# A change to a kernel

A Trainium2 kernel in raw Bass. Each change is traced through the code before it is run; then its result is given, and at the end why.

## The inputs

From the reference program:

~~~python
D_MODEL = 1024
BATCH = 1
SEQ = 1024
DEPTH = 1
MEM_LEN = 256
RW_HEADS = 8
RW_HEAD_DIM = 64
RW_WIDTH = RW_HEADS * RW_HEAD_DIM
DECAY_LORA = 64
AAA_LORA = 64
GATE_LORA = 128
RW_COLS = 3 * RW_WIDTH + DECAY_LORA + AAA_LORA + GATE_LORA
GN_EPS = 64e-5
ML_HEADS = 4
ML_HEAD_DIM = 128
ML_WIDTH = ML_HEADS * ML_HEAD_DIM
ML_CONV = 4
ML_CHUNK = 64
ML_COLS = 4 * ML_WIDTH + 2 * ML_HEADS
ML_NORM_EPS = 1e-6
IN_COLS = RW_COLS + ML_COLS + 2 * D_MODEL
D_FF = 2816
FFN_HALF = 0.5
XA_HEADS = 4
XA_HEAD_DIM = D_MODEL // XA_HEADS
NORM_EPS = 1e-5
kernel_name = "hybrid_rwkv7_mlstm_macaron_memxattn"
~~~

The reference program's inputs, by name, type and shape:

~~~text
x: float32 [1, 1024, 1024]
mem: float32 [1, 256, 1024]
ffn1_norm: float32 [1, 1024]
ffn1_w_gate: float32 [1, 1024, 2816]
ffn1_w_up: float32 [1, 1024, 2816]
ffn1_w_down: float32 [1, 2816, 1024]
mix_norm: float32 [1, 1024]
w_in: float32 [1, 1024, 5896]
rw_mu: float32 [1, 1792]
rw_w0: float32 [1, 512]
rw_w2: float32 [1, 64, 512]
rw_a0: float32 [1, 512]
rw_a2: float32 [1, 64, 512]
rw_g2: float32 [1, 128, 512]
rw_k_k: float32 [1, 512]
rw_k_a: float32 [1, 512]
rw_r_k: float32 [1, 8, 64]
rw_gn_w: float32 [1, 512]
rw_gn_b: float32 [1, 512]
ml_conv_w: float32 [1, 4, 1024]
ml_conv_b: float32 [1, 1024]
ml_i_b: float32 [1, 4]
ml_f_b: float32 [1, 4]
ml_norm: float32 [1, 512]
w_up_rw: float32 [1, 512, 1024]
w_up_ml: float32 [1, 512, 1024]
w_out: float32 [1, 1024, 1024]
xa_norm: float32 [1, 1024]
mem_norm: float32 [1, 1024]
xa_wq: float32 [1, 1024, 1024]
xa_wkv: float32 [1, 1024, 2048]
xa_wo: float32 [1, 1024, 1024]
ffn2_norm: float32 [1, 1024]
ffn2_w_gate: float32 [1, 1024, 2816]
ffn2_w_up: float32 [1, 1024, 2816]
ffn2_w_down: float32 [1, 2816, 1024]
final_norm: float32 [1024]
~~~

## The kernel

This version passes the check below. Parts that the changes do not touch are left out, as marked.

~~~python
from contextlib import ExitStack, nullcontext
import numpy as np
import concourse.bass as bass
from concourse import mybir
P = 128
D = 1024
T = 1024
KD = D // P
HALF = 512
NHALF = T // HALF
MEM = 256
FF = 2816
FFC = FF // P
FFK = FFC // 2
PLAIN = 3
FAST = FFC - PLAIN
PLAIN_AT = (1, 45)
SEG = 128
NSEG = T // SEG
NH = 8
HD = 64
RC = 4
MH = 4
XH = 4
# ... lines 25 to 33 left out
XA_SCALE = (D // XH) ** -0.5
# ... lines 35 to 39 left out
AX_X = mybir.AxisListType.X
# ... lines 41 to 44 left out
C_RSC = C_SEL + MH * P
# ... lines 46 to 57 left out
class Steps:
    def __init__(self, sem, names):
        self.sem, self.names, self.n = sem, names, len(names)
        self.where = {name: k + 1 for k, name in enumerate(names)}
        self.next = 0
        assert len(self.where) == self.n
    def sig(self, name):
        assert self.names[self.next % self.n] == name, (name, self.names[self.next % self.n])
        self.next += 1
        return self.sem, 1
    def at(self, name, it):
        return self.sem, (it + 1) * self.n + self.where[name]
L_PE, L_ACT, L_POOL = ["lora"], ["th", "ad", "tw", "ta", "gt"], ["kkr", "sq"]
N_PE, N_ACT, N_DVE = ["ss"], ["lnn", "rinv"], ["ssc", "n1", "n2", "rin", "kk"]
# ... lines 72 to 86 left out
B_DVE = ["dS", "S", "yc", "ve", "g1", "g2", "g3"]
B_POOL = ["bvb", "ysq", "y1", "y2", "y3", "y4"]
M_PE = ["kT", "vT", "S", "num", "dC", "yT"]
M_ACT = ["E", "nm", "ktok", "vtok", "D", "lnv", "rsv"]
M_DVE = ["qe", "P", "dneg", "dmax", "rec", "hm", "st", "C", "mv", "g1", "g2", "g3", "yn", "y1"]
M_POOL = ["arg", "kw", "dec"]
PROD = ["P1", "P6", "P5", "P2", "P7", "P3"]
# ... lines 94 to 100 stand in the diff
ROWS_END = ROWS_SEQ + 17
def layer_kernel(nc, a, out):
    ctx = ExitStack()
    sems = {}
    def sem(name):
        if name not in sems:
            sems[name] = ctx.enter_context(nc.semaphore(name))
        return sems[name]
# ... lines 109 to 116 left out
    k_d = dram("k_d", [KD, P, MEM])
    v_d = dram("v_d", [KD // 2, P, 2, MEM])
# ... lines 119 to 121 left out
    def place(group, after, name, shape, dt=F32):
        at = top.get(group, top[after] if after else base)
# ... lines 124 to 132 left out
    mx = nc.alloc_sbuf_tensor_at("mx", [P, 4 * XH], F32, offset=top["small"] - 128)
    raw = place("common", "small", "raw", [P, 2, KD * P])
    whi = place("common", "small", "whi", [P, 2, KD * P], F32R)
    wlo = place("common", "small", "wlo", [P, 2, KD * P], F32R)
    hhi = place("common", "small", "hhi", [P, KD, T], F32R)
    hlo = place("common", "small", "hlo", [P, KD, T], F32R)
    xT = place("x", "common", "xT", [P, KD, T])
    ahi = place("ffn", "x", "ahi", [P, KD, T], F32R)
    alo = place("ffn", "x", "alo", [P, KD, T], F32R)
# ... lines 142 to 174 left out
    def inside(first, byte, name, shape, dt=F32):
        at = top[first] + byte
# ... lines 177 to 232 left out
    assert top["mix"] <= memq_at
    top["mix"] = memq_at
    kk, ksq = mix("kk"), mix("ksq")
    assert top["mix"] <= memq_at + 4 * 4 * MEM
    zm = mix("zm", block(ML_UNITS))
    Eb, Pb, kw, atok, mktok, hm = (mix(n) for n in ("Eb", "Pb", "kw", "atok", "mktok", "hm"))
    assert top["mix"] <= end // 64 * 64 - 4 * 4096
# ... lines 240 to 242 left out
    assert top["mix"] <= edge
# ... lines 244 to 246 left out
    assert top["x"] + 12 * ROW <= end // 64 * 64 - 7 * 4096
# ... lines 248 to 250 left out
    mo = place("merge", "common", "mo", [P, 2, T])
    def in_h(byte, name, shape, dt=F32):
        assert byte + int(np.prod(shape[1:])) * 4 <= 2 * KD * ROW
        return nc.alloc_sbuf_tensor_at(name, shape, dt, offset=h_at + byte)
    KB = 1024
# ... lines 256 to 262 stand in the diff
    G = [nc.alloc_psum_tensor(f"G{n}", [P, NHALF, HALF], F32) for n in range(4)]
    def flat(ap):
        return ap.rearrange("p a b -> p (a b)")
    def con(col, n=P, rows=P):
        return cst[0:rows, col:col + n]
# ... lines 268 to 272 left out
    credit = 64
# ... lines 274 to 278 left out
    kv_in = sem("kv_in")
# ... lines 280 to 288 left out
    unit_used = sem("unit_used")
    act_free = sem("act_free")
# ... lines 291 to 304 left out
    st_pe, st_act, st_dve = (Steps(sem(n), x) for n, x in (("st_pe", PROD), ("st_act", ["s1", "s5", "silu"]), ("st_dve", ST_DVE)))
    wh_act = Steps(sem("wh_act"), [f"h{n}" for n in range(1, 8)])
    wl_pool = Steps(sem("wl_pool"), WL_POOL)
    xs_act = Steps(sem("xs_act"), ["x0", "x1"])
    t_act = Steps(sem("t_act"), ["h1", "h3", "h2", "h4"])
    t_dve = Steps(sem("t_dve"), T_DVE)
    d_act, d_dve = Steps(sem("d_act"), ["hi"]), Steps(sem("d_dve"), ["lo"])
    e_pe, e_act = Steps(sem("e_pe"), ["h0", "r", "rr"]), Steps(sem("e_act"), ["g0", "g1", "q0", "q1", "r"])
    e_dve, e_pool = Steps(sem("e_dve"), ["x0", "x1"]), Steps(sem("e_pool"), ["f0", "f1"])
    dn_pe, dn_dve = Steps(sem("dn_pe"), ["o0", "o1", "o2"]), Steps(sem("dn_dve"), ["o0", "o1", "o2", "o3"])
    nsq_act = Steps(sem("nsq_act"), ["sq0", "sq1"])
    nsq_dve = Steps(sem("nsq_dve"), ["add0", "add1"])
    nh_act = Steps(sem("nh_act"), ["c0", "c1"])
    nh_dve = Steps(sem("nh_dve"), ["l0", "l1"])
    mh_act = Steps(sem("mh_act"), ["c0", "c1"])
    mh_dve = Steps(sem("mh_dve"), ["h0", "h1", "l0", "l1"])
    rp_dve = Steps(sem("rp_dve"), [f"{x}{r}" for r in range(2) for x in "sdm"])
    cv_dve = Steps(sem("cv_dve"), [f"{x}{r}" for r in range(2) for x in ("s", "t0", "t1", "t2", "t3")])
    gt_dve = sem("gt_dve")
    sp_act = Steps(sem("sp_act"), ["c0", "c1"])
    sp_dve = Steps(sem("sp_dve"), ["l0", "l1"])
    sg_in = [sem("sg_in0"), sem("sg_in1")]
    mg_act = Steps(sem("mg_act"), ["h0", "h1"])
    mg_dve = Steps(sem("mg_dve"), ["p0", "q0", "mo0", "l0", "p1", "q1", "mo1", "l1"])
    n_pe, n_act, n_dve = (Steps(sem(n), x) for n, x in (("n_pe", N_PE), ("n_act", N_ACT), ("n_dve", N_DVE)))
    l_pe, l_act, l_pool = (Steps(sem(n), x) for n, x in (("l_pe", L_PE), ("l_act", L_ACT), ("l_pool", L_POOL)))
    f_pe, f_act, f_dve, f_pool = (Steps(sem(n), x) for n, x in (
        ("f_pe", F_PE), ("f_act", F_ACT), ("f_dve", F_DVE), ("f_pool", F_POOL)))
    b_pe, b_act, b_dve, b_pool = (Steps(sem(n), x) for n, x in (
        ("b_pe", B_PE), ("b_act", B_ACT), ("b_dve", B_DVE), ("b_pool", B_POOL)))
# ... lines 335 to 344 stand in the diff
    MIX_FREE = 1
    LAST = NSEG - 1
    stream = []
    for f in (1, 2):
        if f == 2:
# ... lines 350 to 353 left out
    def runs():
        u = 0
        for names, n, tiles, first in stream:
            yield names, n, tiles, first, u
# ... lines 358 to 372 left out
    def barrier(eng, c):
        c.phase += 1
        eng.drain().then_inc(phase_end, 1)
        eng.wait_ge(phase_end, 3 * c.phase)
    def loop(eng, n):
        return eng.Fori(0, n) if n > 1 else nullcontext(0)
    def pipelined(eng, iteration, ahead=None):
        if ahead:
            ahead(0)
            iteration(0, True, False)
            with eng.Fori(1, NSEG - 1) as i:
                iteration(i, True, True)
            iteration(NSEG - 1, True, True, more=False)
        else:
            iteration(0, True, False)
            with eng.Fori(1, NSEG) as i:
                iteration(i, True, True)
        iteration(NSEG, False, True)
# ... lines 391 to 406 left out
    def bank_act(n):
        return G[n % 2]
    def bank_dve(n):
        return G[2 + n % 2]
    @block.sync
    def _(sp):
        def segment(ap, i):
            return ap.rearrange("u p t -> p u t")[:, :, bass.ds(i * SEG, SEG)]
        def iteration(i, front, back):
            if front and back:
                sp.wait_ge(*f_dve.at("bv", i - 1))
                sp.wait_ge(*f_act.at("vtok", i - 1))
                sp.wait_ge(*f_pool.at("rho", i - 1))
                sp.dma_start(zs[:], segment(zrw_d, i)).then_inc(zs_in, 16)
            if front:
                sp.wait_ge(*m_act.at("D", i - 1))
                cols = bass.ds(i * SEG, SEG)
                sp.dma_start(ab[:], rows_d[0:2, :, cols].unsqueeze(0).to_broadcast([P, 2, MH, SEG])).then_inc(rows_in, 16)
# ... lines 425 to 479 left out
        def ffn_down(name, u0, load):
            last, lo = c.fast + FAST - 1, c.ffn * 2 * FFK
# ... lines 482 to 506 left out
        for names, n, tiles, first, u0 in runs():
# ... lines 508 to 529 left out
    def _(pool):
# ... lines 531 to 535 left out
        tt = nc.gpsimd.tensor_tensor
# ... lines 537 to 551 left out
        def iteration(i, front, back, more=True):
            F, B, M = f_pool, b_pool, m_pool
# ... lines 554 to 642 left out
        for names, n, tiles, first, u0 in runs():
            w, total = tiles * P, n * len(names)
            def split(k, u, turn, behind=2, hi=None, lo=None):
                hi = whi[:, k, 0:w] if hi is None else hi
                lo = wlo[:, k, 0:w] if lo is None else lo
                pool.wait_ge(unit_used, u + (credit + 1 - behind))
# ... lines 649 to 651 left out
                pool.wait_ge(hi_made, u + (credit + 1))
                nc.gpsimd.tensor_tensor(lo, raw[:, k, 0:w], hi.bitcast(F32), ALU.subtract).then_inc(split_made, 1)
            def gates_and_memory(i, behind):
                for r in range(len(names)):
# ... lines 656 to 658 left out
                    hi, lo = (xhi, xlo) if r % 2 else (whi, wlo)
# ... lines 660 to 692 left out
            if names == ["up"]:
                pipelined(pool, iteration, first_keys)
# ... lines 695 to 706 left out
    def _(pe):
        c = Count()
        pe.sem_inc(unit_used, credit)
        for s in PE_STEPS:
            pe.sem_inc(s.sem, s.n)
        pe.sem_inc(st_pe.sem, 2 * st_pe.n)
        def tile3(dst, k, t, hi, lo, start, stop, wh=whi, wl=wlo):
            wh, wl = wh[:, k, t * P:(t + 1) * P], wl[:, k, t * P:(t + 1) * P]
# ... lines 715 to 721 stand in the diff
                    for h in range(NHALF):
                        cols = slice(h * HALF, (h + 1) * HALF)
                        last = tile3(bank[:, h, :], k, t, hi[:, n, cols], lo[:, n, cols], n == 0, n == len(tiles) - 1,
                                     wh, wl)
# ... lines 726 to 731 stand in the diff
        def unit_ready(u):
            pe.wait_ge(split_made, u + (credit + 1))
        def act_bank(n):
            pe.wait_ge(act_free, n + (credit - 1))
        def dve_bank(n):
            pe.wait_ge(dve_free, n + (credit - 1))
        def pairs(n, first, body):
            if first:
                body(0, True)
                with pe.Fori(1, n // 2) as i:
                    body(i, False)
# ... lines 743 to 749 stand in the diff
                    (act_bank if by == "act" else dve_bank)(i * 2 + (count + r))
# ... lines 751 to 760 stand in the diff
            c.norms += 1
            pe.wait_ge(*nsq_dve.at("add1", c.sq - 1))
            pe.wait_ge(consts_in, CONSTS * 16)
            dve_bank(c.dve)
            cols = min(width, HALF)
            for h in range(width // cols):
                last = nc.tensor.matmul(bank_dve(c.dve)[:, h, 0:cols], con(C_ONES), acc[:, h * cols:(h + 1) * cols],
# ... lines 768 to 772 left out
        def fast_pair(q, s, k, held):
# ... lines 774 to 776 left out
            def block(n, dst, hi, lo, start):
                wh, wl = slots[n]
                for t in range(4):
                    cols = slice(t * P, (t + 1) * P)
                    nc.tensor.matmul(dst, wh[:, cols], hi[:, t, :], start=start and t == 0, stop=False, skip_group_check=True)
                    nc.tensor.matmul(dst, wh[:, cols], lo[:, t, :], start=False, stop=False, skip_group_check=True)
                    last = nc.tensor.matmul(dst, wl[:, cols], hi[:, t, :], start=False, stop=t == 3, skip_group_check=True)
# ... lines 784 to 788 left out
            pe.wait_ge(*st_dve.at("g0", it - 2))
# ... lines 790 to 809 left out
            block(6, d_, T4[:, :, HALF:T], T4[:, :, 0:HALF], True).then_inc(unit_used, 2)
        def down():
            lo = c.ffn * 2 * FFK
            def part(bank, v, u, kt, h, start, stop, wh, wl):
                cols = slice(h * HALF, (h + 1) * HALF)
                def at(o):
                    return tile3(bank[:, h, :], u, kt * 4 + o, dh[v % 2][:, kt, cols], dl[v % 2][:, kt, cols], start, stop, wh, wl)
                return at
            def ready(v, at):
                unit_ready(at + c.unit)
                pe.wait_ge(*d_dve.at("lo", at + lo))
            def by_tile(v, at, start=False, stop=False, free=None):
# ... lines 822 to 830 left out
                last.then_inc(unit_used, 1)
# ... lines 832 to 848 left out
            def column(o, h, v):
                wh, wl = (whz, wlz) if v == 20 else (whl, wll)
# ... lines 851 to 898 left out
        def first(i):
# ... lines 900 to 910 left out
        def iteration(i, front, back, more=True):
            F, B, M = f_pe, b_pe, m_pe
            j = i - 1
            g0, g1, g2, m0, m1 = G[0], G[1], G[2], G[3][:, 0, :], G[3][:, 1, :]
            heads = [(e * RC + r, e, r, slice(e * HD, (e + 1) * HD)) for r in range(RC) for e in range(2)]
# ... lines 916 to 1049 left out
            for n in range(1, LEVELS):
# ... lines 1051 to 1065 left out
                pe.wait_ge(*f_act.at(f"Tc{n}b", i))
                four(g0, 1, Tr, lambda n: Wr[:, n, :]).then_inc(*F.sig(f"E{n}b"))
# ... lines 1068 to 1075 left out
            gram(kap, alpha, G[3]).then_inc(*F.sig("B"))
            if not back:
                stay_awake(g0[:, 0, :], 4)
            pe.wait_ge(*f_act.at("Tc", i))
            pe.wait_ge(*f_dve.at("Q", i))
            eight(g0, Tr, Qr).then_inc(*F.sig("UQ"))
# ... lines 1082 to 1096 left out
        def merge():
# ... lines 1098 to 1107 left out
            pe.wait_ge(*b_act.at("Un", LAST))
# ... lines 1109 to 1115 left out
            half(bank_dve(c.dve + 1), 0, 0, output_chunk, uhi, ulo).then_inc(unit_used, 1)
            half(bank_act(c.act), k, 0).then_inc(unit_used, 1)
            with pe.Fori(1, KD // 2) as i:
                for r in range(2):
# ... lines 1120 to 1127 left out
                    last.then_inc(unit_used, 1)
            c.advance(unit=KD, act=KD, dve=KD)
        def gates_and_memory(first, n, part):
            with loop(pe, n) as i:
                for r in range(2):
# ... lines 1133 to 1135 left out
                    product(bank_act(c.act + r), s, range(KD), hhi, hlo).then_inc(unit_used, 1)
                    if part == "keys":
                        dve_bank(i * 2 + (c.dve + r))
                        unit_ready(i * 4 + kv)
                        bank = bank_dve(c.dve + r)
                        for t in range(KD):
                            last = tile3(bank[:, 0, 0:MEM], s, t, memhi[:, t, :], memlo[:, t, :], t == 0, t == KD - 1,
                                         xhi, xlo)
                    else:
                        bank = bank_dve(c.dve)
                        if r == 0:
                            dve_bank(i + c.dve)
                        unit_ready(i * 4 + kv)
                        for m in range(2):
                            rows, dst = slice(m * P, (m + 1) * P), bank[:, m, 0:MEM]
                            for t in range(RC):
                                h, l = memhi[:, r * RC + t, rows], memlo[:, r * RC + t, rows]
                                wh, wl = xhi[:, s, t * MEM:(t + 1) * MEM], xlo[:, s, t * MEM:(t + 1) * MEM]
                                nc.tensor.matmul(dst, h, wh, start=r == 0 and t == 0, stop=False)
                                nc.tensor.matmul(dst, h, wl, start=False, stop=False)
# ... lines 1156 to 1192 stand in the diff
        gemm(ML_UNITS - RC, "act")
        norm(memr[:, 2, :], MEM)
        gemm(RC, "act")
        gemm(1, "act")
        pe.wait_ge(*mh_dve.at("l1", 3))
        gates_and_memory(0, RC, "keys")
        for n in range(RC):
            gates_and_memory(RC + n, 1, "values")
        barrier(pe, c)
        pipelined(pe, iteration, first)
        merge()
        def merged_chunk(t):
            pe.wait_ge(*mg_dve.at(f"l{t % 2}", t // 2))
# ... lines 1206 to 1215 stand in the diff
            pe.wait_ge(*e_act.at(f"q{h}", -1))
            for j in range(h * 4, h * 4 + 4):
                cols = slice(j * P, (j + 1) * P)
                nc.tensor.matmul(G[0][:, 0, j:j + 1], nt_b[:, cols], con(C_ONES, 1), start=True, stop=False)
                last = nc.tensor.matmul(G[0][:, 0, j:j + 1], nsq[:, 1, cols], con(C_ONES, 1), start=False, stop=True)
# ... lines 1221 to 1223 left out
        for bank, name in ((G[1], "r"), (G[2], "rr")):
            for j in range(KD):
                last = nc.tensor.matmul(bank[:, j // 4, j % 4 * P:(j % 4 + 1) * P],
# ... lines 1227 to 1229 left out
    def _(act):
# ... lines 1231 to 1236 left out
        act.sem_inc(act_free, credit)
# ... lines 1238 to 1246 left out
        def output_ready(u):
            act.wait_ge(unit_used, u + (credit + 1))
        def split_chunks(gain, hi, ready, park=False):
# ... lines 1250 to 1253 left out
        def split_chunk(k, gain, hi, park):
# ... lines 1255 to 1257 left out
            if gain:
                activation(hi[:, k, :], x_, ACT.Copy, scale=v1(gain, k)).then_inc(*nh_act.sig(f"c{k % 2}"))
            act.wait_ge(*nsq_dve.at(f"add{k % 2}", c.sq + k // 2 - 1))
            activation(nsq[:, k % 2, :], x_, ACT.Square).then_inc(*nsq_act.sig(f"sq{k % 2}"))
# ... lines 1262 to 1264 left out
        def residual(gain, hi, park=False):
            def ready(k):
                act.wait_ge(dve_free, c.dve + k + 1 + credit)
            split_chunks(gain, hi, ready, park)
            c.advance(unit=KD, dve=KD)
        def norm_root(ms, r):
# ... lines 1271 to 1275 left out
            activation(r, r, ACT.Exp, scale=-0.5).then_inc(norm_r, 1)
            c.advance(norms=1, dve=1)
        def mem_squares():
            act.wait_ge(mem_in, 16)
            for k in range(KD):
                act.wait_ge(*nsq_dve.at(f"add{k % 2}", c.sq + k // 2 - 1))
                activation(memq[:, k % 2, :], memx[:, k, :], ACT.Square).then_inc(*nsq_act.sig(f"sq{k % 2}"))
            c.sq += 4
        def mem_norm():
            norm_root(memr[:, 0, :], memr[:, 1, :])
            for k in range(KD):
                act.wait_ge(*mh_dve.at(f"h{k % 2}", k // 2))
                activation(memhi[:, k, :], memh[:, k % 2, :], ACT.Copy).then_inc(*mh_act.sig(f"c{k % 2}"))
        def weight_hi(q, s, n, k):
# ... lines 1290 to 1304 left out
            else:
                act.wait_ge(unit_used, q * 2 + (c.unit + credit))
# ... lines 1307 to 1319 left out
        def fast_pair(q, s, k, more=True, down=None):
# ... lines 1321 to 1344 left out
        def ffn(own, gain, hi, nms, park=False):
# ... lines 1346 to 1369 left out
            first = c.unit + 2 * FAST
# ... lines 1371 to 1402 left out
            if c.ffn:
                act.wait_ge(*nsq_dve.at("add1", c.sq + 2))
                for h in range(NHALF):
                    cols = slice(h * HALF, (h + 1) * HALF)
# ... lines 1407 to 1494 left out
        def key_roots(i):
# ... lines 1496 to 1498 left out
            activation(flat(rinv[:]), flat(rinv[:]), ACT.Exp, scale=-0.5,
                       bias=cst[:, C_RSC:C_RSC + 1]).then_inc(*n_act.sig("rinv"))
# ... lines 1501 to 1506 left out
        def first(i):
# ... lines 1508 to 1510 left out
        def ahead(i, gate=True):
            act.wait_ge(*l_pe.at("lora", i))
            for r in range(RC):
                last = activation(dec[:, r, 1:DEC], G[1][:, 0, r * P:(r + 1) * P], ACT.Tanh, scale=0.5,
                                  bias=hw0[:, r:r + 1])
            last.then_inc(*l_act.sig("tw"))
            for r in range(RC):
                last = activation(ga[:, r, :], G[1][:, 1, r * P:(r + 1) * P], ACT.Tanh, scale=0.5,
                                  bias=hw0[:, RC + r:RC + r + 1])
# ... lines 1520 to 1522 left out
        def iteration(i, front, back, more=True):
            F, B, M = f_act, b_act, m_act
            j = i - 1
            g0, g1, g2, m0, m1 = G[0], G[1], G[2], G[3][:, 0, :], G[3][:, 1, :]
# ... lines 1527 to 1538 left out
            if back:
                act.wait_ge(*b_pe.at("U", j))
                activation(Un[:].rearrange("p (e r) v -> p e (r v)", e=2), G[3][:, :, 0:RC * HD], ACT.Copy,
                           scale=-1.0).then_inc(*B.sig("Un"))
# ... lines 1543 to 1550 left out
            if front:
                for name, dst, src in (("a", atok, g0[:, 0, :]), ("v", vtok, g1[:, 1, :]), ("k", ktok, g1[:, 0, :]),
# ... lines 1553 to 1556 left out
                    activation(flat(dst[:]), src, ACT.Copy).then_inc(*F.sig(f"{name}tok"))
                act.wait_ge(*m_pe.at("kT", i))
                activation(flat(mktok[:]), m0, ACT.Copy).then_inc(*M.sig("ktok"))
                act.wait_ge(*m_pe.at("vT", i))
                activation(mvx[:, :, 0:SEG], m1.rearrange("p (h v) -> p h v", h=MH), ACT.Copy).then_inc(*M.sig("vtok"))
# ... lines 1562 to 1567 left out
            def output_root():
# ... lines 1569 to 1571 left out
                activation(flat(yrs[:]), flat(yrs[:]), ACT.Exp, scale=-0.5).then_inc(*B.sig("rsv"))
# ... lines 1573 to 1578 left out
            for e, x in enumerate(SETS):
                act.wait_ge(*f_dve.at(f"A{x}", i))
                activation(half(Ar, e), half(Am, e), ACT.Copy).then_inc(*F.sig(f"Ar{x}"))
            for n in range(1, LEVELS):
                for e, x in enumerate(SETS):
                    act.wait_ge(*f_pe.at(f"W{n}{x}", i))
                    activation(half(Wr, e), g1[:, e, :], ACT.Copy).then_inc(*F.sig(f"Wc{n}{x}"))
                    act.wait_ge(*f_pe.at(f"V{n}{x}", i))
                    activation(half(Tr, e), g2[:, e, :], ACT.Copy).then_inc(*F.sig(f"Tc{n}{x}"))
                if n == 1 and back:
                    output_root()
                if n == 3:
                    act.wait_ge(*m_dve.at("mv", i))
                    activation(mrs[:], mmv[:, :, 1], ACT.Ln, bias=cst[:, C_EPS:C_EPS + 1]).then_inc(*M.sig("lnv"))
                    act.wait_ge(*M.at("lnv", i))
                    activation(mrs[:], mrs[:], ACT.Exp, scale=-0.5).then_inc(*M.sig("rsv"))
# ... lines 1595 to 1600 left out
            activation(flat(Tr[:]), flat(g2[:]), ACT.Copy).then_inc(*F.sig("Tc"))
# ... lines 1602 to 1604 left out
            activation(flat(W1m[:]), g2[:, 1, :], ACT.Copy).then_inc(*F.sig("W1c"))
            if back:
                act.wait_ge(*b_pool.at("y4", j))
            activation(flat(gout[:]), g2[:, 0, :], ACT.Copy).then_inc(*F.sig("gev"))
            act.wait_ge(*f_pe.at("Z", i))
            activation(flat(Zm[:]), g0[:, 0, :], ACT.Copy).then_inc(*F.sig("Zc"))
            if more:
                ahead_gate(i + 1)
        def mlstm_rows():
# ... lines 1614 to 1616 left out
            activation(nrow[:], arow[:], ACT.Exp, scale=-1.0).then_inc(act_seq, 1)
            act.wait_ge(act_seq, c.seq + 2)
            activation(nrow[:], nrow[:], ACT.Ln, bias=1.0).then_inc(act_seq, 1)
            c.seq += 3
        def split_output(n):
            activation(yhi[:, (n + RC) % KD, :], yres[:, n, :], ACT.Copy).then_inc(*sp_act.sig(f"c{n % 2}"))
# ... lines 1623 to 1629 left out
        def merge():
# ... lines 1631 to 1633 left out
            def chunks(i, more):
                for r in range(2):
                    act.wait_ge(*mg_dve.at(f"mo{r}", i))
                    activation(hhi[:, i * 2 + r, :], mo[:, r, :], ACT.Copy).then_inc(*mg_act.sig(f"h{r}"))
                    if more:
                        load_gates(i + 1, r)
            with act.Fori(0, KD // 2 - 1) as i:
# ... lines 1641 to 1668 stand in the diff
            act.wait_ge(xc_in[k], 16)
        split_chunks("ffn1_norm", hhi, x_loaded)
        ffn("ffn1_norm", "mix_norm", hhi, nms_a[:], park=True)
        norm_root(nms_e[:], nrm[:])
        act.dma_start(memx[:], a["mem"]).then_inc(mem_in, 16)
        project_rw()
        project_ml()
        barrier(act, c)
        pipelined(act, iteration, first)
        merge()
        act.wait_ge(unit_used, c.unit + credit)
        for k in range(KD):
            act.dma_start(xT[:, k, :], x_park[:, k, :]).then_inc(xc_in[k], 16)
        residual("xa_norm", ahi)
        norm_root(nms_b[:], nrx[:])
        for r in range(2):
            act.wait_ge(kv_out[r], (RC + RC // 2 + 1) * 16)
        act.dma_start(kTx[:], k_d.rearrange("k p m -> p k m")).then_inc(kv_in, 16)
# ... lines 1687 to 1696 stand in the diff
        activation(fin[:, 1], fin[:, 0], ACT.Ln).then_inc(act_seq, 1)
        c.seq += 1
        act.wait_ge(act_seq, c.seq)
        activation(fin[:, 1], fin[:, 1], ACT.Exp, scale=-0.5).then_inc(norm_r, 1)
        act.wait_ge(*e_pe.at("rr", -1))
        activation(nrx[:], flat(G[2][:]), ACT.Copy).then_inc(*e_act.sig("r"))
# ... lines 1703 to 1710 left out
    def _(dve):
        c = Count()
        dve.sem_inc(dve_free, credit)
# ... lines 1714 to 1716 left out
        tt, ts, stt = nc.vector.tensor_tensor, nc.vector.tensor_scalar, nc.vector.scalar_tensor_tensor
# ... lines 1718 to 1721 left out
        def output_ready(u):
            dve.wait_ge(unit_used, u + (credit + 1))
        def add_squares(k, sq, t):
            n, it = k % 2, c.sq + k // 2
            dve.wait_ge(*nsq_act.at(f"sq{n}", it))
            dve.wait_ge(*(nsq_dve.at("add0", it) if n else nsq_dve.at("add1", it - 1)))
            tt(t, t, sq[:, n, :], ALU.add).then_inc(*nsq_dve.sig(f"add{n}"))
        def split_chunk(k, gain, hi, lo, t):
            if gain:
                dve.wait_ge(*nh_act.at(f"c{k % 2}", c.norm + k // 2))
# ... lines 1732 to 1741 left out
        def residual(scale, gain, hi, lo, t, loaded=None):
            def ready(k):
# ... lines 1744 to 1747 left out
                stt(x_, flat(bank_dve(c.dve + k)[:]), scale, x_, ALU.mult, ALU.add).then_inc(dve_free, 1)
                dve.wait_ge(dve_free, c.dve + k + 1 + credit)
# ... lines 1750 to 1767 left out
        def mem_norm():
            ms, r, t = (memr[:, n, :] for n in range(3))
            norm_root(MEM, ms, r, t)
            for k in range(KD):
# ... lines 1772 to 1774 left out
                if n:
                    for m in range(2):
                        dve.wait_ge(*mh_act.at(f"c{m}", k // 2))
                        tt(memlo[:, k - 1 + m, :], memh[:, m, :], memhi[:, k - 1 + m, :].bitcast(F32),
                           ALU.subtract).then_inc(*mh_dve.sig(f"l{m}"))
        def tile_sums(t):
# ... lines 1781 to 1783 left out
            lo = {1: T1[:, 1, t], 2: T2[:, 1, t], 3: T3[:, 1, t], 4: T4[:, t, 0:HALF]}
            f = {1: D1[:, t], 2: D2[:, t], 3: D3[:, t], 4: x11}
            dve.wait_ge(*xs_act.at("x1", it))
# ... lines 1787 to 1998 left out
        def iteration(i, front, back, more=True):
            F, B, M = f_dve, b_dve, m_dve
            j = i - 1
            g0, g1, g2, m0, m1 = G[0], G[1], G[2], G[3][:, 0, :], G[3][:, 1, :]
# ... lines 2003 to 2086 left out
            def first(e):
# ... lines 2088 to 2111 left out
            for n in range(1, LEVELS):
# ... lines 2113 to 2138 left out
                if n == 2:
# ... lines 2140 to 2145 left out
                    tt(CN4, CN4, pairs_of(G[3]), ALU.add).then_inc(*M.sig("C"))
# ... lines 2147 to 2151 left out
                if n == 3:
                    dve.wait_ge(*m_act.at("rsv", i))
                    stt(mnw[:], mrs[:], -0.5, mrs[:], ALU.mult, ALU.mult).then_inc(*M.sig("g1"))
                    dve.wait_ge(*M.at("g1", i))
                    stt(mnw[:], mmv[:, :, 1], ML_EPS, mnw[:], ALU.add, ALU.mult).then_inc(*M.sig("g2"))
                    dve.wait_ge(*M.at("g2", i))
                    stt(mrs[:], mnw[:], 1.5, mrs[:], ALU.add, ALU.mult).then_inc(*M.sig("g3"))
                    dve.wait_ge(*M.at("g3", i))
# ... lines 2160 to 2162 left out
                if n == 4:
# ... lines 2164 to 2167 left out
                    tt(yres[:, 0:RC, bass.ds(i * SEG, SEG)], three(m0), zm[:, 12:16, :], ALU.mult).then_inc(*M.sig("y1"))
# ... lines 2169 to 2173 left out
            tt(Qr[:], copies(C_ID), three(flat(g1[:])), ALU.subtract).then_inc(*F.sig("Q"))
# ... lines 2175 to 2180 left out
            tt(flat(Uf[:]), flat(Ur[:]).bitcast(F32), flat(g0[:]), ALU.add).then_inc(*F.sig("Uf"))
# ... lines 2182 to 2190 left out
        def mlstm_rows():
            for n in range(NSEG):
                cols = slice(n * SEG, (n + 1) * SEG)
# ... lines 2194 to 2199 left out
            step(tt(erow[:, SEG:T].rearrange("p (n t) -> p n t", n=NSEG - 1),
                    arow[:, SEG:T].rearrange("p (n t) -> p n t", n=NSEG - 1),
                    before.to_broadcast([MH, NSEG - 1, SEG]), ALU.add))
        def split_output(n):
            t = (n + RC) % KD
            dve.wait_ge(*sp_act.at(f"c{n % 2}", n // 2))
            tt(ylo[:, t, :], yres[:, n, :], yhi[:, t, :].bitcast(F32), ALU.subtract).then_inc(*sp_dve.sig(f"l{n % 2}"))
        def merge():
# ... lines 2208 to 2210 left out
            with dve.Fori(0, KD // 2) as i:
                for r in range(2):
# ... lines 2213 to 2215 left out
                    banks = [bank_act(c.act + n) if r else bank_dve(c.dve + 1 - n) for n in range(2)]
                    tt(mo[:, r, :], sg[:, r, 0, :], flat(banks[0][:]), ALU.mult).then_inc(*S.sig(f"p{r}"))
                    tt(sg[:, r, 1, :], sg[:, r, 1, :], flat(banks[1][:]), ALU.mult).then_inc(*S.sig(f"q{r}"))
                    dve.wait_ge(*S.at(f"q{r}", i))
                    dve.sem_inc(act_free if r else dve_free, 2)
                    tt(mo[:, r, :], mo[:, r, :], sg[:, r, 1, :], ALU.add).then_inc(*S.sig(f"mo{r}"))
                    dve.wait_ge(*mg_act.at(f"h{r}", i))
# ... lines 2223 to 2247 stand in the diff
        def x_loaded(k):
            dve.wait_ge(xc_in[k], 16)
        def x_reloaded(k):
            dve.wait_ge(xc_in[k], 3 * 16)
        split_chunks("ffn1_norm", hhi, hlo, nt_a[:], x_loaded)
        ffn("mix_norm", hhi, hlo, nt_a[:], nms_a[:], nt_e[:], 2)
# ... lines 2254 to 2263 left out
        assert c.seq == ROWS_END, c.seq
# ... lines 2265 to 2268 left out
        barrier(dve, c)
        pipelined(dve, iteration, first_keys)
        merge()
        residual(1.0, "xa_norm", ahi, alo, nt_b[:], x_reloaded)
        norm_root(T, nms_b[:], nrx[:], nt_b[:])
        def queries(first, n):
            for k in range(first, first + n):
                output_ready(c.unit)
# ... lines 2277 to 2285 stand in the diff
        dve.wait_ge(norm_sum, c.norms + 1)
        ts(ms, G[0][:, 0, 0:KD], 1.0 / D, EPS, ALU.mult, ALU.add).then_inc(norm_ms, 1)
        dve.wait_ge(norm_r, c.norms + 1)
        step(stt(t, r, -0.5, r, ALU.mult, ALU.mult))
        step(tt(t, t, ms, ALU.mult))
        step(stt(r, t, 1.5, r, ALU.add, ALU.mult))
        assert c.seq == FINAL_SEQ, c.seq
        dve.wait_ge(*e_pe.at("r", -1))
        for k in range(2, KD):
            x_ = xT[:, k, :]
            stt(x_, x_, v1("final_norm", k), flat(G[1][:]), ALU.mult, ALU.mult).then_inc(dve_seq, 1)
# ... lines 2297 to 2316 left out
def kernel(**inputs):
# ... lines 2318 to 2323 left out
    def cols(v):
# ... lines 2325 to 2367 left out
~~~

## The check

Each version is built for the chip and then run in the instruction-level simulator with its race detector on. The run must end, and the outputs must be finite and agree with the reference within bounds. A version can fail by a data race, a semaphore race, a deadlock, NaN or inf, wrong values, a read of memory that it has not written, or a refusal by the build. The simulator fills memory that was never written with NaN and refuses most reads of bytes that still belong to an earlier tile. The race detector takes semaphore waits and drains, with what follows from them, as order. Queue order serves between TensorE's matmuls and transposes, except in the row-tile case below; on another engine it does not order a compute instruction's write after an earlier compute instruction's read, whatever the distance. It also counts as data races, when nothing orders them, two engines on one PSUM bank and 32-partition quadrant, reads included; two matmuls from different row tiles of one tiling mode into one bank and quadrant; and two Pool instructions in which different Q7 cores both read or both write the same 16 partitions, the cores being counted from each operand's start partition. A wait on an engine's compute instruction covers its earlier compute instructions. Most reads of SBUF or PSUM bytes last written under another tensor's name are refused, padding included.

## Change 1, to the kernel above

~~~diff
--- before.py
+++ after.py
@@ -94,7 +94,6 @@
 T_DVE = ["d1", "d3", "d2", "d4", "l1", "l3", "l2", "l4"]
 ST_DVE = ["V", "g0", "U3", "c12", "g1", "c22", "c21", "m", "a0", "a1"]
 WL_POOL = ["S1", "S2", "S3", "S4", "l1", "l2", "l3", "l4", "l5", "l6"]
-XQ_ACT = ["q"]
 XP_PE, XP_ACT, XP_DVE = ["S"], ["e"], ["mx", "nmx", "r", "p"]
 XO_PE, XO_ACT, XO_DVE = ["T", "O"], ["pt0", "pt1", "hi"], ["lo"]
 ROWS_SEQ, ROWS_ACT, FINAL_SEQ = 15, 3, 50
@@ -256,7 +255,6 @@
     qT = in_h(0, "qT", [P, KD, T])
     kTx = in_h(32 * KB, "kTx", [P, KD, MEM])
     vx = in_h(40 * KB, "vx", [P, 2, D])
-    qs = in_h(48 * KB, "qs", [P, KD, SEG])
     sx = in_h(52 * KB, "sx", [P, XH, MEM])
     px = in_h(56 * KB, "px", [P, XH, MEM])
     pxt = in_h(60 * KB, "pxt", [P, XH, 2, SEG])
@@ -335,10 +333,9 @@
     m_pe, m_act, m_dve, m_pool = (Steps(sem(n), x) for n, x in (
         ("m_pe", M_PE), ("m_act", M_ACT), ("m_dve", M_DVE), ("m_pool", M_POOL)))
     xp_pe, xp_act, xp_dve = (Steps(sem(n), x) for n, x in (("xp_pe", XP_PE), ("xp_act", XP_ACT), ("xp_dve", XP_DVE)))
-    xq_act = Steps(sem("xq_act"), XQ_ACT)
     xo_pe, xo_act, xo_dve = (Steps(sem(n), x) for n, x in (("xo_pe", XO_PE), ("xo_act", XO_ACT), ("xo_dve", XO_DVE)))
     zs_in, zm_in, rows_out, rows_in = sem("zs_in"), sem("zm_in"), sem("rows_out"), sem("rows_in")
-    ACT_STEPS = (xs_act, t_act, d_act, nsq_act, nh_act, mh_act, sp_act, mg_act, n_act, l_act, f_act, b_act, m_act, xq_act, xp_act, xo_act)
+    ACT_STEPS = (xs_act, t_act, d_act, nsq_act, nh_act, mh_act, sp_act, mg_act, n_act, l_act, f_act, b_act, m_act, xp_act, xo_act)
     DVE_STEPS = (t_dve, d_dve, dn_dve, nsq_dve, nh_dve, mh_dve, rp_dve, cv_dve, sp_dve, mg_dve, n_dve, f_dve, b_dve, m_dve, xp_dve, xo_dve)
     PE_STEPS = (dn_pe, n_pe, l_pe, f_pe, b_pe, m_pe, xp_pe, xo_pe)
     POOL_STEPS = (l_pool, f_pool, b_pool, m_pool)
@@ -715,7 +712,7 @@
             nc.tensor.matmul(dst, wh, hi, start=start, stop=False)
             nc.tensor.matmul(dst, wh, lo, start=False, stop=False)
             return nc.tensor.matmul(dst, wl, hi, start=False, stop=stop)
-        def product(bank, k, tiles, hi, lo, chunk_ready=None, wh=whi, wl=wlo):
+        def product(bank, k, tiles, hi, lo, chunk_ready=None, wh=whi, wl=wlo, half_ready=None):
             if chunk_ready:
                 for n, t in enumerate(tiles):
                     chunk_ready(t)
@@ -726,6 +723,8 @@
                 return last
             for h in range(NHALF):
                 cols = slice(h * HALF, (h + 1) * HALF)
+                if half_ready:
+                    half_ready(h)
                 for n, t in enumerate(tiles):
                     last = tile3(bank[:, h, :], k, t, hi[:, n, cols], lo[:, n, cols], n == 0, n == len(tiles) - 1, wh, wl)
             return last
@@ -743,7 +742,7 @@
             else:
                 with loop(pe, n // 2 if n > 1 else 1) as i:
                     body(i, False)
-        def gemm(n, by, tiles=8, hi=hhi, lo=hlo, chunk_ready=None, after_first=None):
+        def gemm(n, by, tiles=8, hi=hhi, lo=hlo, chunk_ready=None, after_first=None, half_ready=None):
             count = c.act if by == "act" else c.dve
             def body(i, first):
                 for r in range(min(n, 2)):
@@ -751,10 +750,11 @@
                     unit_ready(i * 2 + (c.unit + r))
                     bank = (bank_act if by == "act" else bank_dve)(count + r)
                     product(bank, (c.unit + r) % 2, range(tiles), hi, lo,
-                            chunk_ready if first and r == 0 else None).then_inc(unit_used, 1)
+                            chunk_ready if first and r == 0 else None,
+                            half_ready=half_ready if first and r == 0 else None).then_inc(unit_used, 1)
                     if first and r == 0 and after_first:
                         after_first()
-            pairs(n, chunk_ready, body)
+            pairs(n, chunk_ready or half_ready, body)
             c.advance(unit=n, act=n if by == "act" else 0, dve=n if by == "dve" else 0)
         def norm(acc, width):
             c.sq += 4
@@ -1156,37 +1156,43 @@
                                 last = nc.tensor.matmul(dst, l, wh, start=False, stop=r == 1 and t == RC - 1)
                     last.then_inc(unit_used, 1)
             c.advance(unit=4 * n, act=2 * n, dve=2 * n if part == "keys" else n)
-        def attend(i, front, back, more=True):
-            g0, g1, g2, g3 = G
-            j = i - 1
-            def scores(heads):
+        def attend():
+            g1, g2 = G[1], G[2]
+            def scores(i, heads):
+                bank = flat(G[3 - i % 2 * 3][:])
                 for h in heads:
                     for n in range(2):
-                        last = nc.tensor.matmul(flat(g0[:])[:, h * MEM:(h + 1) * MEM], qs[:, 2 * h + n, :],
+                        last = nc.tensor.matmul(bank[:, h * MEM:(h + 1) * MEM], qT[:, 2 * h + n, i * SEG:(i + 1) * SEG],
                                                 kTx[:, 2 * h + n, :], start=n == 0, stop=n == 1)
                 return last
-            if front:
-                pe.wait_ge(*xp_act.at("e", i - 1))
-                pe.wait_ge(*xq_act.at("q", i))
-                scores(range(XH - 1))
-            if back:
-                pe.wait_ge(*xp_dve.at("p", j))
+            assert bank_act(c.act) is G[1]
+            dve_bank(c.dve + 1)
+            pe.wait_ge(kv_in, (1 + RC) * 16)
+            pe.wait_ge(act_free, c.act - 2 + credit)
+            scores(0, range(XH - 1))
+            pe.wait_ge(act_free, c.act + credit)
+            scores(0, range(XH - 1, XH)).then_inc(*xp_pe.sig("S"))
+            scores(1, range(XH)).then_inc(*xp_pe.sig("S"))
+            for i in range(NSEG):
+                pe.wait_ge(*xp_dve.at("p", i))
                 for h in range(XH):
                     for m in range(2):
                         last = nc.tensor.transpose(flat(g1[:])[:, (2 * h + m) * P:(2 * h + m + 1) * P],
                                                    px[:, h, m * P:(m + 1) * P], con(C_ID))
                 last.then_inc(*xo_pe.sig("T"))
-            if front:
-                scores(range(XH - 1, XH)).then_inc(*xp_pe.sig("S"))
-            if back:
-                pe.wait_ge(*xo_dve.at("lo", j - 1))
+                if i + 2 < NSEG:
+                    pe.wait_ge(*xp_act.at("e", i))
+                    scores(i + 2, range(XH)).then_inc(*xp_pe.sig("S"))
+                pe.wait_ge(*xo_dve.at("lo", i - 1))
                 for n in range(KD):
                     if n % (KD // 2) == 0:
-                        pe.wait_ge(*xo_act.at(f"pt{n // (KD // 2)}", j))
+                        pe.wait_ge(*xo_act.at(f"pt{n // (KD // 2)}", i))
                     for m in range(2):
                         last = nc.tensor.matmul(flat(g2[:])[:, n * P:(n + 1) * P], vx[:, m, n * P:(n + 1) * P],
                                                 pxt[:, n // 2, m, :], start=m == 0, stop=m == 1)
                 last.then_inc(*xo_pe.sig("O"))
+        def attended(h):
+            pe.wait_ge(*xo_dve.at("lo", (h + 1) * (NSEG // 2) - 1))
         ffn(nt_a[:])
         gemm(RW_UNITS, "act", chunk_ready=norm_chunk, after_first=lambda: norm(nt_e[:], T))
         c.norm += 4
@@ -1206,10 +1212,8 @@
         gemm(KD, "dve", chunk_ready=merged_chunk)
         gemm(KD, "act", hi=ahi, lo=alo, chunk_ready=norm_chunk, after_first=lambda: norm(nt_b[:], T))
         c.norm += 4
-        barrier(pe, c)
-        pipelined(pe, attend, lambda i: None)
-        barrier(pe, c)
-        gemm(KD, "dve", hi=ahi, lo=alo)
+        attend()
+        gemm(KD, "dve", hi=ahi, lo=alo, half_ready=attended)
         ffn(nt_b[:])
         pe.wait_ge(*nsq_dve.at("add0", c.sq + 3))
         for h in range(NHALF):
@@ -1641,28 +1645,26 @@
                 chunks(i, True)
             chunks(KD // 2 - 1, False)
             c.advance(unit=KD, act=KD, dve=KD)
-        def next_queries(i):
-            act.wait_ge(*xp_pe.at("S", i - 1))
-            activation(qs[:], qT[:, :, bass.ds(i * SEG, SEG)], ACT.Copy).then_inc(*xq_act.sig("q"))
-        def attend(i, front, back, more=True):
-            g0, g1, g2, g3 = G
-            j = i - 1
-            if back:
-                act.wait_ge(*xo_pe.at("T", j))
+        def attend():
+            g1, g2 = G[1], G[2]
+            def exps(i):
+                bank = flat(G[3 - i % 2 * 3][:])
+                act.wait_ge(*xp_dve.at("nmx", i))
+                act.wait_ge(*xp_dve.at("p", i - 1))
+                for h in range(XH):
+                    last = activation(sx[:, h, :], bank[:, h * MEM:(h + 1) * MEM], ACT.Exp, scale=XA_SCALE,
+                                      bias=mx[:, XH + h:XH + h + 1], accum_out=mx[:, 2 * XH + h:2 * XH + h + 1])
+                last.then_inc(*xp_act.sig("e"))
+            exps(0)
+            for i in range(NSEG):
+                act.wait_ge(*xo_pe.at("T", i))
                 for m in range(2):
                     activation(pxt[:, 2 * m:2 * m + 2].rearrange("p h m t -> p (h m t)"), g1[:, m, :],
                                ACT.Copy).then_inc(*xo_act.sig(f"pt{m}"))
-            if front and more:
-                next_queries(i + 1)
-            if front:
-                act.wait_ge(*xp_dve.at("nmx", i))
-                for h in range(XH):
-                    last = activation(sx[:, h, :], flat(g0[:])[:, h * MEM:(h + 1) * MEM], ACT.Exp, scale=XA_SCALE,
-                                      bias=mx[:, XH + h:XH + h + 1], accum_out=mx[:, 2 * XH + h:2 * XH + h + 1])
-                last.then_inc(*xp_act.sig("e"))
-            if back:
-                act.wait_ge(*xo_pe.at("O", j))
-                activation(ahi[:, :, bass.ds(j * SEG, SEG)], flat(g2[:]).rearrange("p (k t) -> p k t", k=KD),
+                if i + 1 < NSEG:
+                    exps(i + 1)
+                act.wait_ge(*xo_pe.at("O", i))
+                activation(ahi[:, :, i * SEG:(i + 1) * SEG], flat(g2[:]).rearrange("p (k t) -> p k t", k=KD),
                            ACT.Copy).then_inc(*xo_act.sig("hi"))
         act.wait_ge(vec_in, 16)
         def x_loaded(k):
@@ -1687,10 +1689,7 @@
         for n in range(RC):
             act.dma_start(vx[:, :, n * MEM:(n + 1) * MEM], v_d[n]).then_inc(kv_in, 16)
         c.advance(unit=KD, act=KD)
-        act.wait_ge(kv_in, (1 + RC) * 16)
-        barrier(act, c)
-        pipelined(act, attend, next_queries)
-        barrier(act, c)
+        attend()
         residual("ffn2_norm", hhi, park=True)
         ffn("ffn2_norm", None, None, nms_b[:])
         act.wait_ge(norm_ms, c.norms + 1)
@@ -2223,25 +2222,27 @@
                     tt(hlo[:, i * 2 + r, :], mo[:, r, :], hhi[:, i * 2 + r, :].bitcast(F32),
                        ALU.subtract).then_inc(*S.sig(f"l{r}"))
             c.advance(unit=KD, act=KD, dve=KD)
-        def attend(i, front, back, more=True):
-            S, (g0, g1, g2, g3) = xp_dve, G
-            j = i - 1
-            if front:
+        def attend():
+            S = xp_dve
+            def softmax(i):
+                bank = flat(G[3 - i % 2 * 3][:])
                 dve.wait_ge(*xp_pe.at("S", i))
-                nc.vector.reduce_max(mx[:, 0:XH], flat(g0[:]).rearrange("p (h m) -> p h m", h=XH),
-                                     AX_X).then_inc(*S.sig("mx"))
+                nc.vector.reduce_max(mx[:, 0:XH], bank.rearrange("p (h m) -> p h m", h=XH), AX_X).then_inc(*S.sig("mx"))
                 dve.wait_ge(*S.at("mx", i))
                 ts(mx[:, XH:2 * XH], mx[:, 0:XH], -XA_SCALE, None, ALU.mult).then_inc(*S.sig("nmx"))
                 dve.wait_ge(*xp_act.at("e", i))
                 nc.vector.reciprocal(mx[:, 3 * XH:4 * XH], mx[:, 2 * XH:3 * XH]).then_inc(*S.sig("r"))
                 dve.wait_ge(*S.at("r", i))
-                dve.wait_ge(*xo_pe.at("T", j))
+                dve.wait_ge(*xo_pe.at("T", i - 1))
                 tt(px[:], sx[:], mx[:, 3 * XH:4 * XH].unsqueeze(2).to_broadcast([P, XH, MEM]),
                    ALU.mult).then_inc(*S.sig("p"))
-            if back:
-                dve.wait_ge(*xo_act.at("hi", j))
-                cols = bass.ds(j * SEG, SEG)
-                tt(alo[:, :, cols], flat(g2[:]).rearrange("p (k t) -> p k t", k=KD), ahi[:, :, cols].bitcast(F32),
+            softmax(0)
+            for i in range(NSEG):
+                if i + 1 < NSEG:
+                    softmax(i + 1)
+                dve.wait_ge(*xo_act.at("hi", i))
+                cols = slice(i * SEG, (i + 1) * SEG)
+                tt(alo[:, :, cols], flat(G[2][:]).rearrange("p (k t) -> p k t", k=KD), ahi[:, :, cols].bitcast(F32),
                    ALU.subtract).then_inc(*xo_dve.sig("lo"))
         dve.wait_ge(vec_in, 16)
         step(ts(hw0[:], vec[:, VCOL["rw_w0"]:VCOL["rw_w0"] + 2 * RC], 0.5, None, ALU.mult))
@@ -2277,9 +2278,7 @@
                 tt(qT[:, k, :], flat(bank_act(c.act)[:]), nrx[:], ALU.mult).then_inc(act_free, 1)
                 c.advance(unit=1, act=1)
         queries(0, KD)
-        barrier(dve, c)
-        pipelined(dve, attend, lambda i: None)
-        barrier(dve, c)
+        attend()
         residual(1.0, "ffn2_norm", hhi, hlo, nt_b[:])
         ffn(None, None, None, nt_b[:], nms_b[:], nt_b[:], 4)
         ms, r, t = (fin[:, n] for n in range(3))
~~~

### Trace

1. Hunks, in diff order.
 - `XQ_ACT`, `xq_act` and buffer `qs` are removed. `ACT_STEPS` is shortened.
 - `product` and `gemm` gain `half_ready`, which is called before each 512-column half of the first unit.
 - PE `attend` is unrolled. Scores go to `G[3 - i % 2 * 3]`, transposes to G[1], outputs to G[2], and `qT` is read directly.
 - The PE barriers go. The following gemm gets `half_ready=attended`.
 - ACT `attend` is unrolled with `exps(i)`. `next_queries`, its `kv_in` wait and its barriers go.
 - DVE `attend` is unrolled with `softmax(i)`, and its barriers go.

2. Removed names. `qs` had one writer (ACT copy) and one reader (PE). The new operand `qT[:, 2*h+n, i*SEG:(i+1)*SEG]` is [128,128] fp32 in SBUF. It is written under the name `qT` by `tt(qT[:, k, :], ...)` in `queries`, and paired with fp32 `kTx`. The dtype and place of both operands are unchanged.

3. Bank arithmetic. i=0 gives G[3], i=1 gives G[0], i=2 gives G[3], i=7 gives G[0]. Each G is two 2 KiB banks, with heads 0 and 1 in the first and 2 and 3 in the second. Each head finishes its start/stop pair before the next head starts. The Trainium skill's PSUM page says `first_mm` clears bits and not data, so head 2's finished sums survive head 3's start.

4. Entry waits. `dve_bank(c.dve + 1)` waits for `c.dve + credit`, so every DVE-bank evacuation is done and both G[2] and G[3] are free. `act_free >= c.act - 2 + credit` means queries 0 to 5 are in `qT`. Heads 0 to 2 read chunks 0 to 5, which matches. `c.act + credit` then covers chunks 6 and 7 and frees G[0] and G[1] before head 3 and before `scores(1)` writes G[0]. PE takes over the `kv_in` wait for (1+4)*16 = 80, the full count of five DMAs, so `kTx` and `vx` have landed.

5. Semaphore values. `xp_pe` starts at 1. `at("S",0)` is 2 and `at("S",1)` is 3, and two signals precede the loop. `xp_dve` starts at 4; `at("p",0)` is 8 and `at("p",-1)` is 4, already met. `xo_dve.at("lo",-1)` is 1, met. Each is incremented in queue order by one engine after its start value.

6. Does the order deadlock? DVE runs softmax(0): S0, mx, nmx, e0, r, p0. ACT's exps(0) needs nmx0. PE has p0: T0, e0, scores(2), then pt(0), O0. ACT has T0: pt, then exps(1), which needs nmx1 and p0. DVE's softmax(1) has S1 and T0, and gets e1, then p1. ACT then takes O0, gives hi0, and DVE gives lo0. PE at i=1 needs p1, e1, pt(1) and lo0, all reachable. Middle trip i=4: scores(6) waits e4, which exps(4) gave in ACT's trip 3. At i=7 there is no further score or softmax; T7, pt, O7, hi7, lo7 follow. No cycle.

7. PSUM reuse inside the loop. scores(i+2) overwrites bank i after `e` of i; `e` waits nmx, and nmx waits mx, so both readers have finished. G[1] at i+1 comes after PE's own wait for pt1 of i. G[2] at i+1 comes after lo(i), and lo waits hi. All closed.

8. Small buffers. mx(i+1) overwrites the maxima after DVE saw e(i), which implies nmx(i) ended. nmx(i+1) overwrites the bias after that same e(i). exps(i+1) overwrites `sx` and the sums after p(i). r(i+1) overwrites the reciprocals after e(i+1), which itself waited p(i). `px` is rewritten after T(i-1). `pxt` at i+1 comes after ACT waited O(i). Closed by semaphores, not by queue order.

9. Removed barriers and the shared h region. `qT` lies over hhi; `kTx`, `vx`, `sx`, `px`, `pxt` lie over hlo. ACT's residual writes `hhi` after `dve_free >= c.dve + k + 1 + credit`, hence after the first output product. The TensorE page says matmuls complete in program order, so all of attend's reads have ended. DVE writes `hlo` later still; its own `sx` reads ended at p7, and hi7 depends on that. Writes of `ahi` follow O0, which follows the query products that read the old `ahi`.

10. Phase counts: `barrier` counts 3 per phase, and one barrier remains on each of PE, ACT and DVE. `MIX_FREE = 1` names a phase that still exists. Other users of `phase_end` would be in omitted lines; none is printed.

11. `attended(0)` waits lo(3), `attended(1)` waits lo(7). Columns 0 to 511 are segments 0 to 3, so the operands are ready. The destination is the question: at h=0, O7 has been issued, yet ACT and DVE may still read G[2] for hi7 and lo7. The gemm's `dve_bank(c.dve)` does not cover those reads, since attend does not touch `dve_free`. If `bank_dve(c.dve)` were G[2], this would collide. If it is G[3], its last readers were mx6 and e6, both done before p7, which PE waited for.

12. Which parity? From merge to attend, dve advances by 8, then 8, then 1 for the norm, so the parity flips. Of merge's printed writes, `bank_dve(c.dve + 1)` comes first after the wait for `b_act.at("Un", LAST)`, with lines left out between, and `Un` is read from `G[3]`. That swap with that wait fits `c.dve + 1` being G[3], so c.dve is even at merge and odd at attend, giving G[3] for the first output unit. The ffn's own advance is left out, so this is an inference. The act-side assert adds nothing about dve.

13. Second unit r=1: it uses the other bank, and PE has passed lo(7) by then. G[2] is free. `pairs(n, chunk_ready or half_ready, body)` peels trip 0, then `Fori(1, 4)` covers units 2 to 7. The total stays 8.

14. Weighing. Handshakes, aliases and counts close. The riskiest access is the first half-product of the output gemm against the last reads of G[2]. It is closed if `bank_dve(c.dve)` is G[3], which merge's bank order supports. The forecast is a pass; a PSUM race there is the main alternative, and a hidden waiter on later phases is a smaller one.

Verdict before the run: it passes the check (chance of passing: 77 in 100).

### Result

The version failed with a data race.

~~~text
PsumBankConflict: PSUM bank conflict (core 0): Activation READ(G2) and the earlier PE WRITE(G2) both use PSUM bank 4, partitions 0-31, and nothing orders them: the earlier instruction is PE instruction #9757 and engine Activation is only synchronized with PE instructions through #9753.
Prior Instruction I-6931 :  PE Matmult out=[dt.float32@G2_set:[[1024, 128], [1, 512]]] in=[dt.float32r@ahi_61_set+1024:[[8192, 128], [1, 512]], dt.float32r@whi_56_set+1152:[[2048, 128], [1, 128]]] start_tensor_calc=False stop_tensor_calc=False tile_size=(128, 128) tile_position=(0, 0) 
Current Instruction I-9853 : ACT Activation wait:S[xo_pe]>=18 out=[dt.float32r@ahi_61_set+896:[[8192, 128], [1024, 8], [1, 128]]] in=[dt.float32@G2_set:[[1024, 128], [1, 1024]], 0, 1, 0] func=ActivationFunctionType.Copy  update:S[xo_act]++1
~~~

## Trying a fix

Step 11 names the collision on condition that `bank_dve(c.dve)` is G[2]; step 12 wrongly settles on G[3]. The PE write reads `ahi` and `whi` into G2, the first output product, so `c.dve` is even. The ACT read waits `xo_pe` >= 18, and (7+1)*2+2 = 18 makes it `hi` of segment 7. `attended(0)` only waits lo(3), so PE goes on past #9753, which ACT's wait covers, to #9757 in bank 4 while G2 is still to be read. The fault is the diff's placing of attend's outputs in G[2]. A repair that keeps the early start must free the first unit's bank before lo(7). Exchanging the roles of G[2] and G[3] on all three engines does so; waiting lo(7) before half 0 would give up the early start.

~~~diff
--- before.py
+++ after.py
@@ -1158,7 +1158,7 @@
             c.advance(unit=4 * n, act=2 * n, dve=2 * n if part == "keys" else n)
         def attend():
-            g1, g2 = G[1], G[2]
+            g1, g3 = G[1], G[3]
             def scores(i, heads):
-                bank = flat(G[3 - i % 2 * 3][:])
+                bank = flat(G[2 - i % 2 * 2][:])
                 for h in heads:
                     for n in range(2):
@@ -1166,5 +1166,5 @@
                                                 kTx[:, 2 * h + n, :], start=n == 0, stop=n == 1)
                 return last
-            assert bank_act(c.act) is G[1]
+            assert bank_act(c.act) is G[1] and bank_dve(c.dve) is G[2]
             dve_bank(c.dve + 1)
             pe.wait_ge(kv_in, (1 + RC) * 16)
@@ -1189,5 +1189,5 @@
                         pe.wait_ge(*xo_act.at(f"pt{n // (KD // 2)}", i))
                     for m in range(2):
-                        last = nc.tensor.matmul(flat(g2[:])[:, n * P:(n + 1) * P], vx[:, m, n * P:(n + 1) * P],
+                        last = nc.tensor.matmul(flat(g3[:])[:, n * P:(n + 1) * P], vx[:, m, n * P:(n + 1) * P],
                                                 pxt[:, n // 2, m, :], start=m == 0, stop=m == 1)
                 last.then_inc(*xo_pe.sig("O"))
@@ -1647,7 +1647,7 @@
             c.advance(unit=KD, act=KD, dve=KD)
         def attend():
-            g1, g2 = G[1], G[2]
+            g1, g3 = G[1], G[3]
             def exps(i):
-                bank = flat(G[3 - i % 2 * 3][:])
+                bank = flat(G[2 - i % 2 * 2][:])
                 act.wait_ge(*xp_dve.at("nmx", i))
                 act.wait_ge(*xp_dve.at("p", i - 1))
@@ -1665,5 +1665,5 @@
                     exps(i + 1)
                 act.wait_ge(*xo_pe.at("O", i))
-                activation(ahi[:, :, i * SEG:(i + 1) * SEG], flat(g2[:]).rearrange("p (k t) -> p k t", k=KD),
+                activation(ahi[:, :, i * SEG:(i + 1) * SEG], flat(g3[:]).rearrange("p (k t) -> p k t", k=KD),
                            ACT.Copy).then_inc(*xo_act.sig("hi"))
         act.wait_ge(vec_in, 16)
@@ -2226,5 +2226,5 @@
             S = xp_dve
             def softmax(i):
-                bank = flat(G[3 - i % 2 * 3][:])
+                bank = flat(G[2 - i % 2 * 2][:])
                 dve.wait_ge(*xp_pe.at("S", i))
                 nc.vector.reduce_max(mx[:, 0:XH], bank.rearrange("p (h m) -> p h m", h=XH), AX_X).then_inc(*S.sig("mx"))
@@ -2243,5 +2243,5 @@
                 dve.wait_ge(*xo_act.at("hi", i))
                 cols = slice(i * SEG, (i + 1) * SEG)
-                tt(alo[:, :, cols], flat(G[2][:]).rearrange("p (k t) -> p k t", k=KD), ahi[:, :, cols].bitcast(F32),
+                tt(alo[:, :, cols], flat(G[3][:]).rearrange("p (k t) -> p k t", k=KD), ahi[:, :, cols].bitcast(F32),
                    ALU.subtract).then_inc(*xo_dve.sig("lo"))
         dve.wait_ge(vec_in, 16)
~~~

The first output unit now writes G[2], whose last readers are mx6 and e6; both precede p7, for which PE waited. The second unit writes G[3] after `attended(1)` has waited lo(7), which follows hi7. The entry wait on `dve_free` covers both banks, and no count changes. The added assert pins the parity that the message shows. The remaining risk is a second fault behind the removed barriers, in left-out code; a pass is likely. Chance of passing: 85 in 100.

The patched version passed the check.

The run confirms the exchange of G[2] and G[3], and the added assert, which held at build, confirms the even parity. It does not prove any hunk alone, and the patched version was not run on a chip. One sentence above needs correcting: the diff did not place attend's outputs in G[2], where the passing kernel already had them. It left them there, removed the barrier after attend and let the first half wait only for lo(3). The patch cures the fault: the bank that the first output unit takes is no longer the one being read. It gives up nothing of the change; half 0 still waits only for lo(3).

## Why change 1 failed

The PSUM page of the Trainium skill decides the case: a TensorE write and a ScalarE or VectorE read of one bank and quadrant at the same time collide on trn2. DVE's lo(7) read was exposed as well as ACT's. In the passing kernel, `barrier(pe, c)` after attend protected both. A run on a chip could go wrong: the reads may return wrong data, and sums not yet read could be overwritten.

The trace in hindsight. Step 12 went wrong; step 11 had posed the right question. Step 12 said "That swap with that wait fits `c.dve + 1` being G[3], so c.dve is even at merge". The wait for `b_act.at("Un", LAST)` was taken as evidence of which bank is written first, but it fixes no parity. The flip by 8+8+1 was right and its starting point was wrong.

The printed calls point the other way. Before merge there are likely three norms, each taking one dve bank: one in the first ffn, whose call is left out, and those on `nt_e` and `memr`. Keys take 8 and values 4, and the first ffn's own advance is `PLAIN + 1`, or 4. The likely total is odd at merge and even at attend. The assert in the patched version confirms the parity at attend.

Step 13 inherits the error: before the patch, G[2] is the first unit's bank and not the second's. Step 14 named the right access and the PSUM race as the main alternative, then closed it on the guess. Step 7, on the reuse of banks inside the loop, holds.

To carry over. When a barrier between a hand-assigned PSUM phase and a rotating-bank gemm is removed, compute the parity of the gemm's first bank from every advance. Then check that the waits TensorE has passed by its first write cover the phase's last reads of that bank, not only the readiness of its operands.
